# A change to a kernel

A Trainium2 kernel in raw Bass. Each change is traced through the code before it is run; then its result is given, and at the end why.

## The inputs

From the reference program:

~~~python
D_MODEL = 1024
BATCH = 1
SEQ = 256
DEPTH = 2
SSD_EXPAND = 2
SSD_INNER = SSD_EXPAND * D_MODEL
SSD_HEAD_DIM = 64
SSD_HEADS = SSD_INNER // SSD_HEAD_DIM
SSD_GROUPS = 4
SSD_STATE = 128
SSD_CONV = 5
SSD_CHUNK = 128
SSD_CONV_CH = SSD_INNER + 2 * SSD_GROUPS * SSD_STATE
DIFF_HEAD_DIM = 64
DIFF_HEADS = D_MODEL // (2 * DIFF_HEAD_DIM)
DIFF_WIDTH = DIFF_HEADS * 2 * DIFF_HEAD_DIM
Q_BLOCK = 128
ROPE_THETA = 10000.0
MEM_TOKENS = 256
CROSS_HEADS = 4
CROSS_HEAD_DIM = D_MODEL // CROSS_HEADS
CROSS_WIDTH = CROSS_HEADS * CROSS_HEAD_DIM
N_BRANCH = 3
IN_COLS = (SSD_INNER + SSD_CONV_CH + 2 * SSD_HEADS + 4 * DIFF_WIDTH
           + 2 * CROSS_WIDTH + N_BRANCH * D_MODEL)
DEEPNORM_ALPHA = (2 * DEPTH) ** 0.25
DEEPNORM_BETA = (8 * DEPTH) ** -0.25
NORM_EPS = 1e-5
N_META = 16
CONV_GROUPS = 8
CONV_GROUP_DIM = 64
D_CONV = CONV_GROUPS * CONV_GROUP_DIM
CONV_WIDTH = 3
MLA_HEADS = 8
QK_NOPE = 64
QK_ROPE = 32
V_HEAD = 64
Q_LORA = 256
KV_LORA = 128
NEG_INF = -1e30
def setup_inputs(seed=0):
    out = dict(first_inputs(seed))
    for name, value in second_inputs(seed + 1).items():
        if name != "x":
            out[name + "_2"] = value
    return out
def setup_inputs(seed=0):
    import zlib
    import numpy as np
    out = dict(_drawn_inputs(seed))
    spreads = {}
    factors = {'mem': 6.403,
     'conv_b': 8.0,
     'd_skip': 8.0,
     'ssd_norm_w': 8.0,
     'diff_lam': 8.0,
     'diff_norm_w': 8.0,
     'w_mem_kv': 6.037,
     'w_br_cross': 6.103,
     'gate_b': 8.0,
     'ln_g': 3.697,
     'ln_b': 3.611,
     'mix_b_gate_2': 8.0,
     'q_norm_g_2': 8.0,
     'kv_norm_g_2': 8.0}
    for name, (base, spread) in spreads.items():
        noise = np.random.default_rng([zlib.crc32(name.encode()), seed]).standard_normal(out[name].shape)
        drawn = base * np.exp(spread * noise) if base else spread * noise
        out[name] = __import__('jax').numpy.asarray(drawn.astype(out[name].dtype))
    for name, factor in factors.items():
        out[name] = (out[name] * factor).astype(out[name].dtype)
    return out
~~~

## The kernel

This version passes the check below. Parts that the changes do not touch are left out, as marked.

~~~python
import math
from contextlib import ExitStack
import concourse.bass as bass
from concourse import mybir
import numpy as np
F32 = mybir.dt.float32
F32R = mybir.dt.float32r
I32 = mybir.dt.int32
ACT = mybir.ActivationFunctionType
ALU = mybir.AluOpType
AXX = mybir.AxisListType.X
ds = bass.ds
P = 128
D = 1024
KT = D // P
DEPTH = 2
SEQ = 256
META = 16
TOK2 = META + SEQ
TOK_TILES = [(0, 128), (128, 128), (256, 16)]
SSD_INNER, SSD_HEADS, GROUPS, HEADS_PER_GROUP = 2048, 32, 4, 8
Z0, X0 = 0, SSD_INNER
B0 = X0 + SSD_INNER
C0 = B0 + GROUPS * P
DT0 = C0 + GROUPS * P
# ... lines 26 to 30 left out
CONV_TAPS, CONV_TILES = 5, 24
# ... lines 32 to 40 left out
MLA_HEADS, NOPE, ROPE, VH = 8, 64, 32, 64
# ... lines 42 to 45 left out
PB_CONVB, PB_NORM, PB_GATE, PB_LNG, PB_LNB, PB_DNW = 0, 24, 40, 64, 72, 80
PB_ROWS = 81
PA_ROWS = CONV_TAPS * CONV_TILES
PC_LNG, PC_LNB, PC_GATE, PC_CONV, PC_QN, PC_KVN = 0, 24, 48, 64, 76, 78
PC_ROWS = 79
K_ID = 0
# ... lines 52 to 58 left out
K_CAUS = K_SIN2 + TOK2
K_CAUS2 = K_CAUS + 3 * P
K_INV = K_CAUS2 + TOK2
K_EPS = K_INV + 1
K_SIGN = K_EPS + 3
K_SUB = K_SIGN + 1
K_COLS = K_SUB + P
EARLY_LOADS, LATE_LOADS = 7, 13
RAW = 2
PARTS = 4
# ... lines 69 to 75 stand in the diff
A_H, B_H, C_H, D_H = 0, 32, 64, 76
BASE2_Q, BASE2_H = DEPTH * L1_Q, SETUP_H + DEPTH * L1_H
L2_Q, L2_H = 46, 92
# ... lines 79 to 81 left out
SCRATCH = 10368
# ... lines 83 to 92 left out
TWO_PI = 2 * math.pi
C1 = 6.28125
C2 = float(np.float32(np.round((TWO_PI - C1) * 2 ** 20) / 2 ** 20))
C3 = TWO_PI - C1 - C2
MAGIC = 12582912.0
PI_DOWN = 3.1415925
def constants():
# ... lines 100 to 119 left out
    ang = (np.arange(TOK2, dtype=np.float32)[None, :] * inv2[:, None]).astype(np.float32)
    c[:QD, K_COS2:K_COS2 + TOK2] = 1.0
    for h in range(2):
        at = NOPE + h * (ROPE // 2)
# ... lines 124 to 132 left out
def build(nc, a):
    ctx = ExitStack()
    with ctx:
        def sb(name, shape, dt=F32):
            return ctx.enter_context(nc.sbuf_tensor(name, shape, dt))
        def sem(name):
            return ctx.enter_context(nc.semaphore(name))
        def overlaid(name, shape):
            at = -(-nc.sbuf_base // 32) * 32
# ... lines 142 to 145 left out
        const = sb("const", [P, K_COLS])
# ... lines 147 to 149 left out
        mem_hi = sb("mem_hi", [P, KT, SEQ], F32R)
        mem_lo = sb("mem_lo", [P, KT, SEQ], F32R)
        gates, gates_r = overlaid("gates", [P, 6144])
# ... lines 153 to 159 left out
        w_dt = sb("w_dt", [P, DEPTH, KT, 2 * SSD_HEADS])
        w_dt_hi = sb("w_dt_hi", [P, DEPTH, KT, 2 * SSD_HEADS], F32R)
        w_dt_lo = sb("w_dt_lo", [P, DEPTH, KT, 2 * SSD_HEADS], F32R)
        dt_bias = sb("dt_bias_b", [P, DEPTH, 64])
        neg_a = sb("neg_a", [P, DEPTH, 64])
        skip_all = sb("skip_all", [P, DEPTH, SSD_HEADS])
        skip = sb("skip", [P, DEPTH, 16])
        cosT = sb("cosT", [P, SEQ])
        sinT = sb("sinT", [P, SEQ])
# ... lines 169 to 178 left out
        ps = [ctx.enter_context(nc.psum_tensor(f"ps{i}", [P, 512], F32)) for i in range(8)]
        def view(buf, at, n, w):
            return buf[:, at:at + n * w].rearrange("p (n w) -> p n w", w=w)
        ident = const[:, K_ID:K_ID + P]
# ... lines 183 to 209 left out
        class Cut:
            def __init__(self, at=0):
                self.at = at
            def __call__(self, n, w):
                v = view(scratch, self.at, n, w)
                self.at += n * w
                assert self.at <= SCRATCH
# ... lines 217 to 224 stand in the diff
        lam_in = view(gates, 3328, DEPTH, 256)
# ... lines 226 to 232 stand in the diff
        xbc = cut(6, SEQ)
        xbc_t = cut(2, SEQ)
        z_t, z_silu = cut(2, SEQ), cut(4, SEQ)
        x_dt = cut(4, 512)
        cb = cut(1, 768)[:, 0, :]
        y_tmp = cut(1, SEQ)[:, 0, :]
        decay = view(big, 4096, 4, 768)
        dt_x = view(big, 4096, 8, 128)
        cut = Cut()
# ... lines 242 to 250 left out
        cut = Cut(8192)
        part = cut(6, SEQ)
        m_sum = cut(2, SEQ)
        cut = Cut()
        part2, m_sum2 = cut(4, TOK2), cut(2, TOK2)
        cut = Cut()
# ... lines 257 to 260 left out
        cut = Cut()
# ... lines 262 to 266 left out
        s_m, s_m2 = cut(2, 3 * P), cut(2, TOK2)
        p_h, p_h2, pT = view(scratch, 0, 2, 3 * P), view(scratch, 4 * TOK2, 2, TOK2), view(scratch, 8 * TOK2, 2, 432)
        out_tok = view(big, 0, 2, D)
        ident_in = sem("ident_in")
        x_in = [sem(f"x_half_in{h}") for h in range(2)]
        mem_in = [sem(f"mem_half_in{h}") for h in range(2)]
        pos_in = sem("positions_in")
# ... lines 274 to 280 stand in the diff
        lo_ready = sem("weights_lo_ready")
        gd = sem("tile_done")
        gf = [sem(f"bank_free{i}") for i in range(2)]
        out_done = sem("out_done")
        params_in = sem("params_in")
        names = ("idle_ready skip_ready mem_turned mem_ready x_turned xT_ready rows_turned rows_free late_turned late_free dt_hi_ready dt_lo_ready x_hi_ready mem_hi_ready rope_ready x_ready dt_done dt_pre dt_exp a_ready row_done row_hi row_ready cum_ready sel_ready rows_cleared first_tap conv_acc "
# ... lines 287 to 295 left out
        S = {n: sem(n) for n in names.split()}
# ... lines 297 to 305 left out
        def _(sp):
            def const_cols(c, n, s):
                sp.dma_start(const[:, c:c + n], a["constants"][:, c:c + n]).then_inc(s, 16)
            def load(s, dst, src):
                sp.dma_start(dst, src).then_inc(s, 16)
# ... lines 311 to 339 stand in the diff
                    load(late_rows_in, rows_c[at:at + n, :, :], src.rearrange("l b (t p) -> (b t) l p", p=P))
                for at, src in ((PC_QN, a["q_norm_g_2"]), (PC_KVN, a["kv_norm_g_2"])):
                    n = src.shape[1] // P
                    load(late_rows_in, rows_c[at:at + n, :, :], src.rearrange("l (t p) -> t l p", p=P))
                load(late_rows_in, meta_tok[0:META, 0, :], a["meta_tokens_2"])
            def unit(Q, u, l, *pieces):
                slot = slot_of(Q, 2 * u)
                moves = [(raw_at(slot)[:, k0:k0 + nk, c0:c0 + n], wcols(name, l, wk, nk, c, n)) for k0, nk, c0, n, name, wk, c in pieces]
                if turning(Q, 2 * u):
                    sp.wait_ge(lo_ready, 2 * RAW_FREED[2 * Q + u] + LO_CREDIT)
                else:
                    sp.wait_ge(lo_ready, 4 * Q + 2 * u + (LO_CREDIT - 2))
                for dst, src in moves:
                    sp.dma_start(dst, src).then_inc(wr[slot], 16)
# ... lines 354 to 356 left out
            def halves(Q, u, l, name, c, c2):
                unit(Q, u, l, (0, KT, 0, P, name, 0, c), (0, KT, P, P, name, 0, c2))
            for l in range(DEPTH):
                L = l * L1_Q
# ... lines 361 to 379 stand in the diff
                    Q = L + i * 4 + B_Q
                    for u, (name, c) in enumerate((("w_in", DQ0), ("w_in", DK0), ("w_in", DV0), ("w_in", CQ0),
                                                   ("w_mem_kv", 0), ("w_mem_kv", D), ("w_in", DG0), ("w_in", CG0))):
                        cols(Q, u, l, name, c + i * 256)
                with sp.Fori(0, 4) as i:
# ... lines 385 to 398 left out
            with sp.Fori(0, DEPTH) as l:
# ... lines 400 to 405 left out
                with sp.Fori(0, 4) as i:
# ... lines 407 to 409 left out
                    sp.wait_ge(gd, l * (2 * L2_H) + i * 10 + (2 * (BASE2_H + M3_H) - 4))
# ... lines 411 to 414 left out
                    sp.dma_start(w_ukv, wcols("w_ukv_2", l, 0, 1, i * 256, 256)).then_inc(S["mla_weights"], 16)
# ... lines 416 to 422 left out
            sp.wait_ge(S["out_copied_act"], 1)
            sp.dma_start(a["out"][0, 0:P, 0:512], out_tok[:, 0, 0:512]).then_inc(out_done, 16)
            sp.wait_ge(S["out_copied_dve"], 1)
            sp.dma_start(a["out"][0, P:2 * P, 0:512], out_tok[:, 1, 0:512]).then_inc(out_done, 16)
            sp.wait_ge(S["out_copied_act"], 2)
            sp.dma_start(a["out"][0, 0:P, 512:D], out_tok[:, 0, 512:D]).then_inc(out_done, 16)
            sp.wait_ge(S["out_copied_dve"], 2)
            sp.dma_start(a["out"][0, P:2 * P, 512:D], out_tok[:, 1, 512:D]).then_inc(out_done, 16)
            sp.wait_ge(out_done, 64)
        @block.gpsimd
        def _(pool):
            def add_bias(NL, n):
                pool.wait_ge(S["bias_ready"], NL + 1)
                pool.wait_ge(S["x_ready"], NL * KT + KT + KT)
                for o in range(KT):
                    x = xT[:, o, TOK2 - n:TOK2]
# ... lines 439 to 444 stand in the diff
                    pool.drain()
                    pool.tensor_copy(skip[h * 64:(h + 1) * 64, l, :],
                                     skip_all[h * 64:(h + 1) * 64, l, :].rearrange("p (t h) -> p h t", h=2)[:, h, :])
# ... lines 448 to 464 left out
        def _(pe):
# ... lines 466 to 493 left out
            mem = (mem_hi, mem_lo)
# ... lines 495 to 512 left out
            def mean_tiles(NL, n):
                pe.wait_ge(S["x_summed"], NL + 1)
                mm(ps[2][:, 0:n], const[:, K_SUB:K_SUB + P], x_sum[:, 0, 0:n], start=True, stop=True).then_inc(S["mean_done"], 1)
# ... lines 516 to 540 left out
            def idle_products(out, count):
                for j in range(count):
                    mm(out[:, 0:SEQ], idle[:, 0:P], idle, start=True, stop=True)
            def turn_tokens(tok, banks, arrived, turned):
                for b in range(4):
                    if b % 2 == 0:
                        pe.wait_ge(arrived[b // 2], 16)
                    for f in range(2 * b, 2 * b + 2):
                        for t in range(2):
                            m = pe.transpose(banks[b][:, (f % 2) * SEQ + t * P:(f % 2) * SEQ + (t + 1) * P],
# ... lines 551 to 564 stand in the diff
                for rows_x, n in ((rows_a, PA_ROWS), (rows_b, PB_ROWS)):
                    for l in range(DEPTH):
                        m = pe.transpose(ps[5][:, at:at + n], rows_x[0:n, l, :], const[0:n, K_ID:K_ID + n])
                        at += n
                m.then_inc(S["rows_turned"], 1)
            def turn_late():
                pe.wait_ge(late_rows_in, 16 * 7)
# ... lines 572 to 577 left out
            def first_tile():
# ... lines 579 to 584 left out
                    pe.wait_ge(S["x_ready"], j + 1)
                    m = mm(ps[0][:, 0:SEQ], w_hi[:, 0, j, :], x1[1][:, j, :], start=False, stop=(j == KT - 1))
                m.then_inc(gd, 1)
# ... lines 588 to 599 stand in the diff
                        for j in range(KT):
                            xh, xl = [x[:, j, META + t * P:META + (t + 1) * P] for x in (x_hi, x_lo)]
                            wh, wl = [w[:, ds(l, 1), j, :].rearrange("p a c -> p (a c)") for w in (w_dt_hi, w_dt_lo)]
                            mm(out, xh, wh, start=(j == 0), stop=False)
                            mm(out, xh, wl, start=False, stop=False)
                            m = mm(out, xl, wh, start=False, stop=(j == KT - 1))
                        m.then_inc(S["dt_done"], 1)
# ... lines 607 to 620 left out
                for g in range(GROUPS):
                    Q, T, G = L + g * 4 + A_Q, LH + g * 8 + A_H, l * GROUPS + g
                    if g == 0:
                        if l == 0:
# ... lines 625 to 635 stand in the diff
                    if l == g == 0:
                        pe.wait_ge(S["late_free"], 1)
                    pe.wait_ge(S["conv_ready"], G * 6 + 4)
                    for t in range(2):
                        for j in range(4):
                            m = pe.transpose(ps[4 + 3 * t][:, j * P:(j + 1) * P], xbc[:, j, t * P:(t + 1) * P], ident)
# ... lines 642 to 644 left out
                        m = mm(ps[6][:, t * SEQ:(t + 1) * SEQ], xbc[:, 4, t * P:(t + 1) * P], xbc[:, 5, :], start=True, stop=True)
                    m.then_inc(S["cb_done"], 1)
# ... lines 647 to 652 stand in the diff
                        pe.wait_ge(S["rows_cleared"], l + 1)
                    def spread_rows(j):
# ... lines 655 to 785 left out
                def project_out(Q, T, NL, x, n, merged, other_bank=0, heads=2):
                    pe.wait_ge(S["merged_ready"], merged + 3)
# ... lines 788 to 794 left out
                    pe.wait_ge(S["merged_ready"], merged + 4)
# ... lines 796 to 918 left out
        def _(act):
            def fn(out, in_, f, **kw):
                return act.activation(out, in_, f, **kw)
            def copy(out, in_, scale=1.0):
                return act.activation(out, in_, ACT.Copy, scale=scale)
# ... lines 924 to 926 left out
            def split(Q, p):
# ... lines 928 to 933 left out
                copy(w_hi[:, p % PARTS, :, :], raw_at(slot)[:, :, (p % 2) * P:(p % 2 + 1) * P]).then_inc(hi_ready, 1)
# ... lines 935 to 939 left out
            def first_squares(NL, b_col, params, n):
                copy(norm_bias[:, :], params[:, ds(b_col, KT)]).then_inc(S["bias_ready"], 1)
                c = slice(TOK2 - n, TOK2)
                for h in range(2):
                    act.wait_ge(S["centred"], NL * 2 + h + 1)
                    t = slice(2 * h, 2 * h + 2)
                    fn(squares[:, t, 0:n], xT[:, t, c], ACT.Square).then_inc(S["sq_ready"], 1)
            def square(T, o, n):
                act.wait_ge(gf[o % 2], T + o // 2 + 2)
                fn(squares[:, o, 0:n], xT[:, o, TOK2 - n:TOK2], ACT.Square).then_inc(S["sq_ready"], 1)
            def layer_norm(NL, eps, n, last_split, final=False):
                c = slice(TOK2 - n, TOK2)
                act.wait_ge(S["off_done"], NL + 1)
                fn(off2[:, 0:n], ps[4][:, 0:n], ACT.Square).then_inc(S["off_squared"], 1)
                act.wait_ge(S["var_ready"], NL + 1)
                fn(rstd_in[:, 0:n], rstd[:, 0:n], ACT.Sqrt, bias=const[:, K_EPS + eps:K_EPS + eps + 1]).then_inc(S["rstd_ready"], 1)
# ... lines 956 to 958 left out
                for o in range(KT):
                    act.wait_ge(S["ln_scaled"], NL * KT + o + 1)
                    fn(x_hi[:, o, c], xT[:, o, c], ACT.Identity, bias=norm_bias[:, o:o + 1]).then_inc(S["x_hi_ready"], 1)
# ... lines 962 to 973 stand in the diff
            for b in range(4):
                x_first(b)
# ... lines 976 to 978 left out
            at = 0
            for dst, pieces in ((pa_all, ((0, PA_ROWS, 0.5),)),
                                (pb_all, ((PB_CONVB, PB_NORM, 0.5), (PB_NORM, PB_GATE, 1.0), (PB_GATE, PB_LNG, 0.5), (PB_LNG, PB_ROWS, 1.0)))):
                n = dst.shape[2]
                for lo, hi, s in pieces:
# ... lines 984 to 992 stand in the diff
                fn(neg_a[:, :, :], neg_a[:, :, :], ACT.Exp).then_inc(S["nega_exp"], 1)
                copy(head_sel[2 * SSD_HEADS:P, :], const[2 * SSD_HEADS:P, K_ID:K_ID + SSD_HEADS])
                for r in (0, SSD_HEADS):
                    m = copy(head_sel[r:r + SSD_HEADS, :], const[r:r + SSD_HEADS, K_ID + r:K_ID + r + SSD_HEADS])
                m.then_inc(S["sel_ready"], 1)
                act.wait_ge(S["lam_dot"], 1)
                fn(stats[:, 4:8], stats[:, 0:4], ACT.Exp).then_inc(S["lam_exp"], 1)
            def x_copy(b):
                act.wait_ge(S["x_ready"], KT)
                copy(xT[:, 2 * b:2 * b + 2, META:TOK2], pair(x_banks[b])).then_inc(S["xT_ready"], 1)
            def late_copies():
                act.wait_ge(S["late_turned"], 1)
                for lo, hi, s in ((0, PC_GATE, 1.0), (PC_GATE, PC_CONV, 0.5), (PC_CONV, PC_ROWS, 1.0)):
                    copy(pc_all[:, :, lo:hi], ps[4][:, 0:DEPTH * PC_ROWS].rearrange("p (l n) -> p l n", l=DEPTH)[:, :, lo:hi], s)
                meta = ps[4][:, SEQ:SEQ + KT * META].rearrange("p (f s) -> p f s", f=KT)
                copy(xT[:, :, 0:META], meta)
                copy(x_hi[:, :, 0:META], meta).then_inc(S["late_free"], 1)
# ... lines 1010 to 1015 stand in the diff
                for g in range(GROUPS):
                    Q, T, G = L + g * 4 + A_Q, LH + g * 8 + A_H, l * GROUPS + g
                    def conv_tanh(j):
                        act.wait_ge(S["conv_acc"], G * 6 + j + 1)
# ... lines 1020 to 1026 stand in the diff
                        done(T, j)
                        bank = {2: ps[6], 3: ps[5]}.get(j, ps[j % 2]) if g == 0 else ps[j % 2]
                        copy(conv_in[:, j, 2:2 + SEQ], bank[:, 0:SEQ]).then_inc(gf[j % 2], 1)
                        act.drain()
                        first = g * 4 + j if j < 4 else g + 16 + 4 * (j - 4)
# ... lines 1032 to 1037 stand in the diff
                            if j == 1:
                                small_params()
                            if j in (2, 3):
# ... lines 1041 to 1047 stand in the diff
                        done(T, 6 + j)
                        copy(z_silu[:, j, :], ps[j % 2][:, 0:SEQ])
                        if j >= 2:
                            act.wait_ge(S["conv_ready"], G * 6 + j + 3)
# ... lines 1052 to 1063 stand in the diff
                        act.drain()
                    cuts = ((0, 0, slice(0, 256), slice(0, 256)), (0, 1, slice(256, 384), slice(128, 256)),
                            (1, 0, slice(384, 512), slice(256, 384)), (1, 1, slice(512, 768), slice(256, 512)))
                    def decays(j):
                        act.wait_ge(S["bc_done"], G * 8 + j + 1)
                        for d, t, to, of in cuts:
                            at = d * SSD_HEADS + g * HEADS_PER_GROUP + j
# ... lines 1071 to 1075 left out
                        fn(decay[:, j % 4, :], expo[:, j % 2, :], ACT.Exp, scale=-1.0).then_inc(S["decay_ready"], 1)
                    def gate(j):
                        done(T, 10 + j)
                        fn(gate1[:, ds(g * 6 + j, 1), :].rearrange("p a s -> p (a s)"), ps[j % 2][:, 0:SEQ], ACT.Tanh, scale=0.5,
                           bias=pb_[:, ds(l * PB_ROWS + g * 6 + (PB_GATE + j), 1)]).then_inc(gf[j % 2], 1)
                        split(Q, 10 + j + 4)
                    def square_y(p):
# ... lines 1083 to 1085 left out
                        fn(y_sq[:, p % 2, :], y_ssd[:, g * 4 + p, :], ACT.Square).then_inc(S["y_squared"], 1)
# ... lines 1087 to 1101 left out
                def y_first(c):
                    copy(y_hi[:, 4 * c:4 * c + 4, :], y_all[:, 4 * c:4 * c + 4, :]).then_inc(S["y_hi_ready"], 1)
                for i in range(4):
                    Q, T, N = L + i * 4 + B_Q, LH + i * 8 + B_H, l * 4 + i
                    def evac(k, out, scale=1.0):
                        done(T, k)
                        copy(out, ps[k % 2][:, 0:SEQ], scale).then_inc(gf[k % 2], 1)
                    if l == i == 0:
                        dt_weights(1)
                    def rotate(pair):
# ... lines 1112 to 1114 left out
                        for r in range(0, P, DIFF_DIM // 2):
                            to = r ^ (DIFF_DIM // 2)
                            act.dma_start(qk[to:to + DIFF_DIM // 2, t, :], qk_raw[r:r + DIFF_DIM // 2, t, :]).then_inc(rot_in[pair], 16)
# ... lines 1118 to 1140 left out
                    if i == 0:
                        act.wait_ge(S["ssq_done"], l + 1)
                        copy(rs_ssd[:, 0, :], ps[7][:, 0:SEQ]).then_inc(S["ssd_sum"], 1)
# ... lines 1144 to 1154 left out
                    for h in range(2):
                        act.wait_ge(S["mix_turned"], N * 2 + h + 1)
                        copy(p_mixT[h].rearrange("p a b -> p (a b)"), ps[6 + h][:, :]).then_inc(S["mixT_ready"], 1)
                    for e in range(2):
                        done(T, 12 + e)
                        fn(dg[:, e, :], ps[e][:, 0:SEQ], ACT.Tanh, scale=0.5).then_inc(S["dg_tanh"], 1)
# ... lines 1161 to 1167 left out
                    fn(cg_t[:, 0, :], ps[0][:, 0:SEQ], ACT.Tanh, scale=0.5).then_inc(S["cg_tanh"], 1)
                    split(Q, 18)
                    act.wait_ge(S["pv_done"], N + 1)
                    fn(o_sq, ps[2][:, :], ACT.Square).then_inc(S["o_squared"], 1)
                    act.wait_ge(S["cturned"], N + 1)
                    copy(pcT.rearrange("p a b -> p (a b)"), ps[5][:, :]).then_inc(S["cT_ready"], 1)
# ... lines 1174 to 1176 left out
                    fn(cg_t[:, 1, :], ps[1][:, 0:SEQ], ACT.Tanh, scale=0.5).then_inc(S["cg_tanh"], 1)
# ... lines 1178 to 1183 left out
                    fn(o_rs, o_rs2, ACT.Sqrt).then_inc(S["o_rsq"], 1)
                    if i == 0:
                        fn(rs_ssd[:, 1, :], rs_ssd[:, 0, :], ACT.Sqrt, scale=1.0 / SSD_INNER,
                           bias=const[:, K_EPS + 2:K_EPS + 3]).then_inc(S["ssd_rs"], 1)
                for i in range(4):
# ... lines 1189 to 1200 left out
                    copy(x_hi[:, ds(i * 2, 2), META:TOK2], m_sum).then_inc(S["merged_hi"], 1)
# ... lines 1202 to 1211 left out
            def feed_forward(f, Q, T, NL, b_col, size, final=False):
                def hidden_hi(i, j):
                    act.wait_ge(gf[j], T + i * 2 + 3)
                    copy(h_hi[:, ds(i * 2 + j, 1), 0:size].rearrange("p a s -> p (a s)"), ff_h[:, j, 0:size]).then_inc(S["h_hi_ready"], 1)
                for j in range(2):
                    done(T, j)
                    fn(ff_t[:, j, 0:size], ps[j][:, 0:size], ACT.Tanh, scale=0.5).then_inc(S["ff_tanh"], 1)
# ... lines 1219 to 1224 left out
                with act.Fori(1, FT // 2) as i:
                    for j in range(2):
                        done(T + i * 2, j)
                        fn(ff_t[:, j, 0:size], ps[j][:, 0:size], ACT.Tanh, scale=0.5).then_inc(S["ff_tanh"], 1)
# ... lines 1229 to 1249 left out
            for l in range(DEPTH):
# ... lines 1251 to 1254 left out
                def evac(T, k, out, scale=1.0, m=P, bank=None):
                    done(T, k)
                    copy(out, (bank or ps[k % 2])[0:m, 0:TOK2], scale).then_inc(gf[k % 2], 1)
# ... lines 1258 to 1262 left out
                fn(lat_sq, lat_raw, ACT.Square).then_inc(S["lat_squared"], 1)
# ... lines 1264 to 1269 left out
                fn(lat_rs[:, 0:2, :], lat_rs[:, 0:2, :], ACT.Sqrt).then_inc(S["lrs_ready"], 1)
# ... lines 1271 to 1275 left out
                for i in range(4):
                    Q, T, N = L + i + M3_Q, LH + i * 5 + M3_H, l * 4 + i
                    def gate(j):
                        done(T, 6 + j)
                        fn(gate2[:, i * 4 + j, 0:size], ps[j % 2][:, 0:size], ACT.Tanh, scale=0.5,
                           bias=pc_[:, ds(row + i * 4 + (PC_GATE + j), 1)]).then_inc(gf[j % 2], 1)
                    for h in range(2):
                        done(T, h)
                        copy(q_head[0:QD, h, :], ps[h][0:QD, 0:TOK2], MLA_SCALE)
                        copy(q_rot[NOPE:QD, h, :], ps[h][QD:P, 0:TOK2], MLA_SCALE).then_inc(gf[h], 1)
# ... lines 1286 to 1288 left out
                    copy(v2_tok[:, 0, :], ps[0][:, 0:2 * VH]).then_inc(gf[0], 1)
                    done(T, 5)
                    copy(v2_tok[:, 1, :], ps[1][:, 0:2 * VH])
                    copy(v2_tok[0:META, 2, :], ps[1][0:META, 2 * VH:4 * VH]).then_inc(gf[1], 1)
# ... lines 1293 to 1295 left out
                    for h in range(2):
# ... lines 1297 to 1300 left out
                        fn(p_h2[0:META, h, :], s_m2[0:META, h, :], ACT.Exp, bias=stats[0:META, 34 + 3 * h:35 + 3 * h],
                           accum_out=stats[0:META, 40 + 3 * h:41 + 3 * h]).then_inc(S["p2_ready"], 1)
                    for h in range(2):
# ... lines 1304 to 1306 left out
                        copy(pT[0:META, h, 2 * TOK2 - P:2 * TOK2 - P + META],
                             ps[6 + h][0:META, 2 * TOK2 - P:2 * TOK2 - P + META]).then_inc(S["p2T_ready"], 1)
# ... lines 1309 to 1315 left out
                    copy(y2_hi[:, ds(i + 4, 1), :].rearrange("p a s -> p (a s)"), ps[2][:, 0:TOK2]).then_inc(S["mla_hi"], 1)
                    split(Q, 7)
                for q in range(4):
# ... lines 1319 to 1322 left out
                    copy(x_hi[:, 2 * q:2 * q + 2, TOK2 - size:TOK2], m_sum2[:, :, 0:size]).then_inc(S["merged_hi"], 1)
# ... lines 1324 to 1334 left out
            def out_copy(k):
                act.wait_ge(S["out_turned"], k + 1)
                copy(out_tok[:, k % 2, (k // 2) * 512:(k // 2 + 1) * 512], out_bank[k][:, :]).then_inc(S["out_copied_act"], 1)
            for o in range(KT):
                act.wait_ge(S["ln_scaled"], (4 * DEPTH - 1) * KT + o + 1)
                fn(xT[:, o, META:TOK2], xT[:, o, META:TOK2], ACT.Identity, bias=norm_bias[:, o:o + 1]).then_inc(S["x_out"], 1)
# ... lines 1341 to 1343 left out
        def _(v):
            tt, ts, stt = v.tensor_tensor, v.tensor_scalar, v.scalar_tensor_tensor
# ... lines 1346 to 1354 left out
            def wide(x, n):
                return x.unsqueeze(1).to_broadcast([x.shape[0], n, x.shape[1]])
            def split(Q, p):
                v.wait_ge(hi_ready, 4 * Q + p + 1)
                tt(w_lo[:, p % PARTS, :, :], raw_at(slot_of(Q, p))[:, :, (p % 2) * P:(p % 2 + 1) * P], wh_f[:, p % PARTS, :, :],
                   ALU.subtract).then_inc(lo_ready, 1)
# ... lines 1361 to 1391 stand in the diff
                tt(x_lo[:, t, META:TOK2], pair(x_banks[b]), xh_f[:, t, META:TOK2], ALU.subtract).then_inc(S["x_ready"], 2)
            for b in range(4):
# ... lines 1394 to 1397 left out
            def dt_weights(l):
                v.wait_ge(S["dt_hi_ready"], l + 1)
                tt(w_dt_lo[:, l, :, :], w_dt[:, l, :, :], w_dt_hi[:, l, :, :].bitcast(F32), ALU.subtract).then_inc(S["dt_lo_ready"], 1)
            def lam_products():
                v.wait_ge(params_in, 16 * 4)
# ... lines 1403 to 1419 left out
            def sum_tile(T, NL, o, scale, n, third=None):
# ... lines 1421 to 1424 left out
                if o < SUB:
                    stt(xT[:, o, c], xT[:, o, c], scale, p, ALU.mult, ALU.add).then_inc(gf[o % 2], 1)
# ... lines 1427 to 1434 left out
            def centre(NL, scale, n):
# ... lines 1436 to 1439 left out
                for h in range(2):
                    t = xT[:, 2 * h:2 * h + 2, c]
                    tt(t, t, wide(ps[2][:, 0:n], 2), ALU.subtract).then_inc(S["centred"], 1)
# ... lines 1443 to 1454 left out
            def layer_norm(NL, g_col, b_col, params, n, last_split, final=False):
# ... lines 1456 to 1462 left out
                def lower(o):
                    v.wait_ge(S["x_hi_ready"], NL * KT + KT + o + 1)
                    stt(x_lo[:, o, c], xT[:, o, c], params[:, ds(b_col + o, 1)], xh_f[:, o, c], ALU.add,
                        ALU.subtract).then_inc(S["x_ready"], 1)
# ... lines 1467 to 1469 left out
                tt(rstd[:, 0:n], ps[3][:, 0:n], off2[:, 0:n], ALU.subtract).then_inc(S["var_ready"], 1)
# ... lines 1471 to 1497 left out
                lower(5)
                scaled(7)
# ... lines 1500 to 1506 stand in the diff
                    bias_l = flat(dt_bias[:, ds(l, 1), :])
                    for t in range(2):
# ... lines 1509 to 1511 left out
                    stt(dt_x[:, 1, :], dt_x[:, 0, :], -1.0, dt_x[:, 0, :], ALU.mult, ALU.min).then_inc(S["dt_pre"], 1)
# ... lines 1513 to 1540 left out
                for g in range(GROUPS):
# ... lines 1542 to 1552 left out
                    def conv_silu(j):
                        v.wait_ge(S["conv_tanh"], G * 6 + j + 1)
                        stt(xbc[:, j, :], xbc_t[:, j % 2, :], 1.0, xbc[:, j, :], ALU.add, ALU.mult).then_inc(S["conv_ready"], 1)
                    def z_silu_tile(j):
                        read(T, 6 + j)
                        stt(z_silu[:, j, :], (z_t if j < 2 else xbc_t)[:, j % 2, :], 1.0, z_silu[:, j, :], ALU.add, ALU.mult)
# ... lines 1559 to 1568 stand in the diff
                    split(Q, 10)
                    split(Q, 11)
                    split(Q, 12)
                    if g == 0:
                        v.wait_ge(S["row_hi"], l + 1)
                        tt(cum_rows[SSD_HEADS:2 * SSD_HEADS, :], ps[3][0:SSD_HEADS, :], cum_rows[0:SSD_HEADS, :].bitcast(F32),
                           ALU.subtract).then_inc(S["row_ready"], 1)
                    for t in range(2):
                        v.wait_ge(S["xs_turned"], G * 2 + t + 1)
                        for d in range(2):
                            first = d * SSD_HEADS + g * HEADS_PER_GROUP
                            dt_wide = dt_tok[:, t, first:first + HEADS_PER_GROUP].unsqueeze(2).to_broadcast([P, HEADS_PER_GROUP, 64])
# ... lines 1581 to 1586 stand in the diff
                    tt(cb[:, 384:512], ps[6][:, 0:128], ml[:, P:2 * P], ALU.mult)
                    tt(cb[:, 512:768], ps[6][:, 256:512], ml, ALU.mult)
                    v.drain()
# ... lines 1590 to 1614 left out
                if l == 0:
                    v.wait_ge(S["rope_ready"], 1)
# ... lines 1617 to 1619 left out
                    v.wait_ge(S["xT_ready"], 4)
                def y_rest(c):
                    v.wait_ge(S["y_hi_ready"], l * 8 + c + 1)
                    t = slice(4 * c, 4 * c + 4)
                    tt(y_lo[:, t, :], y_all[:, t, :], y_hi[:, t, :].bitcast(F32), ALU.subtract).then_inc(S["y_split"], 1)
# ... lines 1625 to 1627 left out
                for i in range(4):
# ... lines 1629 to 1671 left out
                    def silu_gate(k, e, t_buf, out, ready):
                        v.wait_ge(S[ready], N * 2 + e + 1)
                        stt(out[:, e, :], t_buf[:, e, :], 1.0, ps[k % 2][:, 0:SEQ], ALU.add, ALU.mult).then_inc(gf[k % 2], 1)
# ... lines 1675 to 1708 left out
                    stt(flat(y_cross[:, ds(i * 2, 2), :]), ps[4][:, :], 0.5, flat(cg_s), ALU.mult, ALU.mult).then_inc(S["cross_ready"], 1)
# ... lines 1710 to 1713 left out
                for i in range(4):
# ... lines 1715 to 1735 left out
                    tt(x_lo[:, ds(i * 2, 2), META:TOK2], m_sum, xh_f[:, ds(i * 2, 2), META:TOK2], ALU.subtract).then_inc(S["merged_ready"], 1)
# ... lines 1737 to 1747 left out
            def feed_forward(f, Q, T, NL, g_col, b_col, size, final=False):
                def gated(i, j):
                    v.wait_ge(S["ff_tanh"], f * FT + i * 2 + j + 1)
                    stt(ff_g[:, j, 0:size], ff_t[:, j, 0:size], 1.0, ps[j][:, 0:size], ALU.add, ALU.mult).then_inc(gf[j], 1)
# ... lines 1752 to 1934 left out
~~~

## The check

Each version is built for the chip and then run in the instruction-level simulator with its race detector on. The run must end, and the outputs must be finite and agree with the reference within bounds. A version can fail by a data race, a semaphore race, a deadlock, NaN or inf, wrong values, a read of memory that it has not written, or a refusal by the build. The simulator fills memory that was never written with NaN and refuses most reads of bytes that still belong to an earlier tile.

## Change 1, to the kernel above

~~~diff
--- before.py
+++ after.py
@@ -69,7 +69,7 @@
 UNIT_INC = 32
 LO_CREDIT = 3
 WARM = 30
-WARM_MEM, WARM_X, WARM_W = 4, 4, 8
+WARM_X, WARM_W = 8, 8
 SETUP_H = 0
 L1_Q, L1_H = 42, 80
 A_Q, B_Q, C_Q, D_Q = 0, 16, 32, 40
@@ -217,8 +217,7 @@
                 return v
         cut = Cut()
         x_tok = cut(2, D)
-        cut = Cut(SCRATCH - 2 * D)
-        mem_tok = cut(2, D)
+        mem_tok = view(gates, 4096, 2, D)
         idle = gates[:, 0:SEQ]
         meta_tok = view(gates, 1536, 1, D)
         rows_a, rows_b, rows_c = [view(gates, 2560 + 256 * n, DEPTH, P) for n in range(3)]
@@ -226,7 +225,6 @@
         ang, red = view(gates, 3840, 1, SEQ), view(gates, 4096, 4, SEQ)
         pos_i = gates[:, 5120:5120 + SEQ].bitcast(I32)
         x_banks = (ps[2], ps[3], ps[4], ps[7])
-        mem_banks = (ps[5], ps[6], ps[0], ps[1])
         cut = Cut()
         conv_in = cut(6, SEQ + 4)
         expo = view(scratch, 0, 2, 768)
@@ -274,7 +272,7 @@
         tabs_in = sem("tabs_in")
         rows_in = sem("conv_rows_in")
         late_rows_in = sem("late_rows_in")
-        w_dt_in = sem("w_dt_in")
+        w_dt_in = [sem(f"w_dt_in{l}") for l in range(DEPTH)]
         rot_in = [sem("q_rotated_in"), sem("k_rotated_in")]
         wr = [sem(f"weights_in{i}") for i in range(RAW + 1)]
         hi_ready = sem("weights_hi_ready")
@@ -311,29 +309,24 @@
             def spread(src):
                 return src.unsqueeze(0).to_broadcast([P, src.shape[0]])
             const_cols(K_ID, P, ident_in)
-            load(pos_in, pos_i, spread(a["positions"][0]))
-            const_cols(K_INV, 5, pos_in)
-            for src, dst, s in ((a["mem"][0], mem_tok, mem_in), (a["x"][0], x_tok, x_in)):
+            def tokens_in(src, dst, s):
                 for h in range(2):
                     c = slice(h * (D // 2), (h + 1) * (D // 2))
                     sp.dma_start(dst[:, :, c], src.rearrange("(t p) d -> p t d", p=P)[:, :, c]).then_inc(s[h], 16)
-            def early_params():
-                load(rows_in, rows_a[0:PA_ROWS, :, :], a["conv_w"].rearrange("l k (t p) -> (k t) l p", p=P))
-                for at, src in ((PB_CONVB, a["conv_b"]), (PB_NORM, a["ssd_norm_w"]), (PB_LNG, a["ln_g"]),
-                                (PB_LNB, a["ln_b"]), (PB_DNW, a["diff_norm_w"])):
-                    n = src.shape[1] // P
-                    load(rows_in, rows_b[at:at + n, :, :], src.rearrange("l (t p) -> t l p", p=P))
-                load(rows_in, rows_b[PB_GATE:PB_GATE + 24, :, :], a["gate_b"].rearrange("l b (t p) -> (b t) l p", p=P))
+            tokens_in(a["x"][0], x_tok, x_in)
+            def step_weights(l):
+                load(w_dt_in[l], w_dt[:, l, :, :], a["w_in"][l].rearrange("(k p) c -> p k c", p=P)[:, :, DT0:DT0 + 64])
+            def step_params():
+                load(pos_in, pos_i, spread(a["positions"][0]))
+                const_cols(K_INV, 5, pos_in)
+                step_weights(0)
+                for dst, src in ((neg_a, a["a_log"]), (dt_bias, a["dt_bias"])):
+                    load(params_in, dst.rearrange("p l n -> p (l n)"), spread(src.rearrange("l d h -> (l d h)")))
+                load(params_in, skip_all.rearrange("p l n -> p (l n)"), spread(a["d_skip"].rearrange("l h -> (l h)")))
+                load(params_in, lam_in.rearrange("p l n -> p (l n)"), spread(a["diff_lam"].rearrange("l a b -> (l a b)")))
             def late_params():
                 const_cols(P, K_INV - P, tabs_in)
                 const_cols(K_SUB, P, tabs_in)
-                for l in range(DEPTH):
-                    load(w_dt_in, w_dt[:, l, :, :], a["w_in"][l].rearrange("(k p) c -> p k c", p=P)[:, :, DT0:DT0 + 64])
-                    if l == 0:
-                        for dst, src in ((neg_a, a["a_log"]), (dt_bias, a["dt_bias"])):
-                            load(params_in, dst.rearrange("p l n -> p (l n)"), spread(src.rearrange("l d h -> (l d h)")))
-                        load(params_in, skip_all.rearrange("p l n -> p (l n)"), spread(a["d_skip"].rearrange("l h -> (l h)")))
-                        load(params_in, lam_in.rearrange("p l n -> p (l n)"), spread(a["diff_lam"].rearrange("l a b -> (l a b)")))
                 for at, src in ((PC_LNG, a["ln_g_2"]), (PC_LNB, a["ln_b_2"]), (PC_GATE, a["mix_b_gate_2"]),
                                 (PC_CONV, a["conv_w_2"])):
                     n = src.shape[1] * src.shape[2] // P
@@ -361,19 +354,20 @@
                 for g in range(GROUPS):
                     Q = L + g * 4 + A_Q
                     cols(Q, 0, l, "w_in", X0 + g * 512)
-                    if l == g == 0:
-                        early_params()
                     cols(Q, 1, l, "w_in", X0 + 256 + g * 512)
                     if l == g == 0:
+                        step_params()
+                    if g == 0 and l:
+                        sp.wait_ge(S["merged_ready"], l * 4)
+                    halves(Q, 2, l, "w_in", B0 + g * P, C0 + g * P)
+                    if l == g == 0:
                         late_params()
-                    if g == 0:
-                        if l == 0:
-                            sp.wait_ge(S["mem_ready"], 4)
-                        else:
-                            sp.wait_ge(S["merged_ready"], l * 4)
-                    halves(Q, 2, l, "w_in", B0 + g * P, C0 + g * P)
                     cols(Q, 3, l, "w_in", Z0 + g * 512)
                     cols(Q, 4, l, "w_in", Z0 + 256 + g * 512)
+                    if l == g == 0:
+                        sp.wait_ge(S["rope_ready"], 1)
+                        tokens_in(a["mem"][0], mem_tok, mem_in)
+                        step_weights(1)
                     for j in range(3):
                         cols(Q, 5 + j, l, "w_in", GL0 + 256 * j + g * 768)
                 for i in range(4):
@@ -439,6 +433,30 @@
                     m = pool.tensor_tensor(x, x, norm_bias[:, o:o + 1].to_broadcast([P, n]), ALU.add)
                 m.then_inc(S["x_full"], 1)
             pool.memset(idle, 0.0).then_inc(S["idle_ready"], 1)
+            pts, ptt = pool.tensor_scalar, pool.tensor_tensor
+            pool.wait_ge(pos_in, 32)
+            an = ang[:, 0, :]
+            pool.tensor_copy(red[:, 2, :], pos_i)
+            pool.drain()
+            pts(an, red[:, 2, :], const[:, K_INV:K_INV + 1], None, ALU.mult)
+            pool.drain()
+            pts(red[:, 2, :], an, 1.0 / TWO_PI, MAGIC, ALU.mult, ALU.add)
+            pool.drain()
+            pts(red[:, 3, :], red[:, 2, :], -MAGIC, None, ALU.add)
+            for c in (C1, C2, C3):
+                pool.drain()
+                pts(red[:, 1, :], red[:, 3, :], -c, None, ALU.mult)
+                pool.drain()
+                ptt(an, red[:, 1, :], an, ALU.add)
+            pool.drain()
+            pts(red[:, 0, :], an, PI_DOWN, -PI_DOWN, ALU.min, ALU.max)
+            pts(red[:, 2, :], an, math.pi / 2, -TWO_PI, ALU.is_gt, ALU.mult)
+            pool.drain()
+            pts(red[:, 1, :], an, math.pi / 2, None, ALU.add)
+            pool.drain()
+            ptt(red[:, 1, :], red[:, 1, :], red[:, 2, :], ALU.add)
+            pool.drain()
+            pts(red[:, 1, :], red[:, 1, :], PI_DOWN, -PI_DOWN, ALU.min, ALU.max).then_inc(S["angles_ready"], 1)
             pool.wait_ge(params_in, 16 * 4)
             for l in range(DEPTH):
                 for h in range(2):
@@ -551,14 +569,18 @@
                                              tok[:, t, f * P:(f + 1) * P], ident)
                     m.then_inc(S[turned], 1)
             pe.wait_ge(S["idle_ready"], 1)
-            idle_products(ps[7], WARM_MEM)
+            idle_products(ps[7], WARM_X)
             pe.wait_ge(ident_in, 16)
-            turn_tokens(mem_tok, mem_banks, mem_in, "mem_turned")
-            idle_products(ps[7], WARM_X)
             turn_tokens(x_tok, x_banks, x_in, "x_turned")
-            pe.wait_ge(S["mem_ready"], 1)
             idle_products(ps[5], WARM_W)
-            pe.wait_ge(S["mem_ready"], 4)
+            def turn_mem(b):
+                pe.wait_ge(mem_in[b // 2], 16)
+                if b:
+                    pe.wait_ge(S["mem_ready"], b)
+                for f in range(2 * b, 2 * b + 2):
+                    for t in range(2):
+                        m = pe.transpose(ps[5][:, (f % 2) * SEQ + t * P:(f % 2) * SEQ + (t + 1) * P], mem_tok[:, t, f * P:(f + 1) * P], ident)
+                m.then_inc(S["mem_turned"], 1)
             def turn_rows():
                 pe.wait_ge(rows_in, 16 * EARLY_LOADS)
                 at = 0
@@ -588,12 +610,11 @@
                 turn_rows()
                 proj(0, 0, 1, 1, x1)
                 proj(0, 0, 2, 2, x1, own=ps[6])
-                pe.wait_ge(S["xT_ready"], 2)
-                pe.wait_ge(tabs_in, 32)
             tri_le, tri_ge = mu[:, 0:P], ml[:, P:2 * P]
             for l in range(DEPTH):
                 L, LH = l * L1_Q, l * L1_H + SETUP_H
                 def dt_tiles():
+                    pe.wait_ge(S["xT_ready"], 2)
                     pe.wait_ge(S["dt_lo_ready"], l + 1)
                     for t in range(2):
                         out = ps[2 + t][:, 0:64]
@@ -625,11 +646,15 @@
                             first_tile()
                         else:
                             first_three(Q, T, x1, l * KT, SEQ)
-                        dt_tiles()
+                            dt_tiles()
                     for k in range(3 if g == 0 else 0, 9):
                         if l == g == 0 and k == 3:
                             pe.wait_ge(S["rows_free"], 1)
+                        if l == 0 and g == 1 and k in (0, 2, 4, 6):
+                            turn_mem(k // 2)
                         proj(Q, T, k, k, x1, own=ps[5] if g == 0 and k == 3 else None)
+                        if l == g == 0 and k == 4:
+                            dt_tiles()
                         if l == g == 0 and k == 5:
                             pe.wait_ge(S["xT_ready"], 4)
                             turn_late()
@@ -647,6 +672,7 @@
                     if g == 0:
                         for k in range(9, 9 + 1):
                             proj(Q, T, k, k, x1)
+                        pe.wait_ge(tabs_in, 32)
                         cumulate()
                         pe.wait_ge(S["cum_ready"], l + 1)
                         pe.wait_ge(S["row_ready"], l + 1)
@@ -962,12 +988,21 @@
             taps, pb_, pc_ = [t[:, :, :].rearrange("p l n -> p (l n)") for t in (pa_all, pb_all, pc_all)]
             def pair(bank):
                 return bank[:, :].rearrange("p (f s) -> p f s", f=2)
-            for b in range(4):
+            def load(s, dst, src):
+                act.dma_start(dst, src).then_inc(s, 16)
+            load(rows_in, rows_a[0:PA_ROWS, :, :], a["conv_w"].rearrange("l k (t p) -> (k t) l p", p=P))
+            for at, src in ((PB_CONVB, a["conv_b"]), (PB_NORM, a["ssd_norm_w"]), (PB_LNG, a["ln_g"]),
+                            (PB_LNB, a["ln_b"]), (PB_DNW, a["diff_norm_w"])):
+                n = src.shape[1] // P
+                load(rows_in, rows_b[at:at + n, :, :], src.rearrange("l (t p) -> t l p", p=P))
+            load(rows_in, rows_b[PB_GATE:PB_GATE + 24, :, :], a["gate_b"].rearrange("l b (t p) -> (b t) l p", p=P))
+            def mem_copy(b):
                 act.wait_ge(S["mem_turned"], b + 1)
-                copy(mem_hi[:, 2 * b:2 * b + 2, :], pair(mem_banks[b])).then_inc(S["mem_hi_ready"], 1)
-            act.wait_ge(S["angles_ready"], 1)
-            fn(sinT[:, :], red[:, 0, :], ACT.Sin, scale=const[:, K_SIGN:K_SIGN + 1])
-            fn(cosT[:, :], red[:, 1, :], ACT.Sin).then_inc(S["rope_ready"], 1)
+                copy(mem_hi[:, 2 * b:2 * b + 2, :], pair(ps[5])).then_inc(S["mem_hi_ready"], 1)
+            def rope_tables():
+                act.wait_ge(S["angles_ready"], 1)
+                fn(sinT[:, :], red[:, 0, :], ACT.Sin, scale=const[:, K_SIGN:K_SIGN + 1])
+                fn(cosT[:, :], red[:, 1, :], ACT.Sin).then_inc(S["rope_ready"], 1)
             def x_first(b):
                 act.wait_ge(S["x_turned"], b + 1)
                 copy(x_hi[:, 2 * b:2 * b + 2, META:TOK2], pair(x_banks[b])).then_inc(S["x_hi_ready"], 2)
@@ -984,9 +1019,8 @@
                     m = copy(dst[:, :, lo:hi], ps[5][:, at:at + DEPTH * n].rearrange("p (l n) -> p l n", l=DEPTH)[:, :, lo:hi], s)
                 at += DEPTH * n
             m.then_inc(S["rows_free"], 1)
-            act.wait_ge(tabs_in, 32)
             def dt_weights(l):
-                act.wait_ge(w_dt_in, 16 * DEPTH)
+                act.wait_ge(w_dt_in[l], 16)
                 copy(w_dt_hi[:, l, :, :], w_dt[:, l, :, :]).then_inc(S["dt_hi_ready"], 1)
             def small_params():
                 act.wait_ge(params_in, 16 * 4)
@@ -1010,6 +1044,8 @@
             x_copy(0)
             x_copy(1)
             dt_weights(0)
+            rope_tables()
+            act.wait_ge(S["idle_ready"], 1)
             for l in range(DEPTH):
                 L, LH = l * L1_Q, l * L1_H + SETUP_H
                 turned_layers = l + 1
@@ -1020,7 +1056,7 @@
                         if j >= 2:
                             act.wait_ge(S["conv_ready"], G * 6 + j - 1)
                         fn(xbc_t[:, j % 2, :], xbc[:, j, :], ACT.Tanh).then_inc(S["conv_tanh"], 1)
-                    zeros = view(const, K_CAUS2, 6, 2)
+                    zeros = view(gates, 0, 6, 2) if l == g == 0 else view(const, K_CAUS2, 6, 2)
                     copy(conv_in[:, :, 0:2], zeros)
                     copy(conv_in[:, :, 2 + SEQ:4 + SEQ], zeros)
                     for j in range(6):
@@ -1032,6 +1068,8 @@
                         fn(xbc[:, j, :], conv_in[:, j, 0:SEQ], ACT.Identity, scale=taps[:, ds(l * PA_ROWS + first, 1)],
                            bias=pb_[:, ds(l * PB_ROWS + first + PB_CONVB, 1)]).then_inc(S["first_tap"], 1)
                         split(Q, j + 4)
+                        if l == 0 and g == 1 and j in (0, 2, 4):
+                            mem_copy(j // 2)
                         if j:
                             conv_tanh(j - 1)
                         if l == g == 0:
@@ -1041,7 +1079,7 @@
                                 x_copy(j)
                             if j == 5:
                                 late_copies()
-                        if g == 0 and j == 2:
+                        if g == 0 and j == (2 if l else 4):
                             act.wait_ge(S["dt_pre"], l + 1)
                             fn(dt_x[:, 2, :], dt_x[:, 1, :], ACT.Exp).then_inc(S["dt_exp"], 1)
                     def z_tile(j):
@@ -1052,12 +1090,15 @@
                         fn((z_t if j < 2 else xbc_t)[:, j % 2, :], ps[j % 2][:, 0:SEQ], ACT.Tanh, scale=0.5).then_inc(gf[j % 2], 1)
                         split(Q, 6 + j + 4)
                     z_tile(0)
+                    if l == 0 and g == 1:
+                        mem_copy(3)
                     conv_tanh(5)
                     z_tile(1)
                     z_tile(2)
                     if g == 0:
                         z_tile(3)
                     if g == 0:
+                        act.wait_ge(tabs_in, 32)
                         act.wait_ge(S["row_done"], l + 1)
                         copy(cum_rows[0:SSD_HEADS, :], ps[3][0:SSD_HEADS, :]).then_inc(S["row_hi"], 1)
                         copy(cum_tok[:, :, :].rearrange("p t h -> p (t h)"), ps[2][:, 0:2 * 64]).then_inc(S["cum_ready"], 1)
@@ -1361,31 +1402,12 @@
             for s in (gf[0], gf[1], S["att_ready"], S["cross_ready"], S["mla_ready"]):
                 v.sem_inc(s, 1)
             v.sem_inc(lo_ready, LO_CREDIT)
-            v.wait_ge(pos_in, 32)
-            an = ang[:, 0, :]
-            v.tensor_copy(red[:, 2, :], pos_i)
-            v.drain()
-            ts(an, red[:, 2, :], const[:, K_INV:K_INV + 1], None, ALU.mult)
-            v.drain()
-            ts(red[:, 2, :], an, 1.0 / TWO_PI, MAGIC, ALU.mult, ALU.add)
-            v.drain()
-            ts(red[:, 3, :], red[:, 2, :], -MAGIC, None, ALU.add)
-            for c in (C1, C2, C3):
-                v.drain()
-                stt(an, red[:, 3, :], -c, an, ALU.mult, ALU.add)
-            v.drain()
-            ts(red[:, 0, :], an, PI_DOWN, -PI_DOWN, ALU.min, ALU.max)
-            ts(red[:, 2, :], an, math.pi / 2, -TWO_PI, ALU.is_gt, ALU.mult)
-            v.drain()
-            stt(red[:, 1, :], an, math.pi / 2, red[:, 2, :], ALU.add, ALU.add)
-            v.drain()
-            ts(red[:, 1, :], red[:, 1, :], PI_DOWN, -PI_DOWN, ALU.min, ALU.max).then_inc(S["angles_ready"], 1)
             def pair(bank):
                 return bank[:, :].rearrange("p (f s) -> p f s", f=2)
-            for b in range(4):
+            def mem_rest(b):
                 v.wait_ge(S["mem_hi_ready"], b + 1)
                 t = slice(2 * b, 2 * b + 2)
-                tt(mem_lo[:, t, :], pair(mem_banks[b]), mem_hi[:, t, :].bitcast(F32), ALU.subtract).then_inc(S["mem_ready"], 1)
+                tt(mem_lo[:, t, :], pair(ps[5]), mem_hi[:, t, :].bitcast(F32), ALU.subtract).then_inc(S["mem_ready"], 1)
             def x_rest(b):
                 v.wait_ge(S["x_hi_ready"], 2 * b + 2)
                 t = slice(2 * b, 2 * b + 2)
@@ -1500,7 +1522,6 @@
                 lower(6)
                 lower(7)
                 last_split()
-            v.wait_ge(tabs_in, 32)
             for l in range(DEPTH):
                 L, LH = l * L1_Q, l * L1_H + SETUP_H
                 def dt_exponent():
@@ -1559,10 +1580,14 @@
                     for j in range(6):
                         conv(j)
                         split(Q, j + 4)
+                        if l == 0 and g == 1 and j in (0, 2, 4):
+                            mem_rest(j // 2)
                         if j:
                             conv_silu(j - 1)
-                        if g == 0 and j == 1:
+                        if g == 0 and j == (1 if l else 3):
                             dt_exponent()
+                    if l == 0 and g == 1:
+                        mem_rest(3)
                     conv_silu(5)
                     if g == 0:
                         dt_softplus()
@@ -1581,6 +1606,7 @@
                             m = tt(x_dt[:, 2 * d + t, :].rearrange("p (h c) -> p h c", c=64),
                                    ps[4 + 3 * t][:, :].rearrange("p (h c) -> p h c", c=64), dt_wide, ALU.mult)
                     m.then_inc(S["xdt_ready"], 1)
+                    v.wait_ge(tabs_in, 32)
                     v.wait_ge(S["cb_done"], G + 1)
                     tt(cb[:, 0:256], ps[6][:, 0:256], mu, ALU.mult)
                     tt(cb[:, 256:384], ps[6][:, 384:512], mu[:, 0:P], ALU.mult)
~~~

### Trace

1. The diff, hunk by hunk.
- Constants: `WARM_MEM` goes and `WARM_X` becomes 8.
- Views: `mem_tok` moves from the scratch tail to gates columns 4096..6143. `mem_banks` is removed. `w_dt_in` becomes one semaphore per layer.
- SP: x tokens load first. The row loads leave. `step_params`, `late_params`, the mem load and `step_weights(1)` are placed between the weight units of l=g=0. The `mem_ready` wait goes.
- Pool: computes the rotary angles in `ang`/`red`.
- PE: `turn_mem` runs in l=0, g=1 through ps[5]. `dt_tiles` moves after k=4 in layer 0. The `xT_ready` and `tabs_in` waits move.
- ACT: issues the row loads, runs `rope_tables` before the loop, takes zeros from gates, runs `mem_copy` in g=1, waits for `dt_pre` at j=4, and waits for `tabs_in` later.
- DVE: loses the angles, runs `mem_rest` in g=1, runs `dt_exponent` at j=3, and waits for `tabs_in` before the masks.

2. Gates columns. `idle` is 0..255, `meta_tok` 1536..2559, rows 2560..3327, `lam_in` 3328..3839, `ang` 3840..4095, `red` 4096..5119, `pos_i` 5120..5375. `mem_tok` covers all of `red` and `pos_i`. Can the mem DMA land while they are read? SP runs `sp.wait_ge(S["rope_ready"], 1)` first. That increment sits on the cosine, after the sine on the same ACT queue. Both follow `angles_ready`, which follows the drained Pool reads of `pos_i`. This overlap is ordered.

3. Can gate writes reach `mem_tok` early? `gate1` tile g*6+j holds 256 columns. g=0 covers 0..1535, g=1 covers 1536..3071, g=2 covers 3072..4607. The first overlap is tile 16, at g=2, j=4. The last read is `turn_mem(3)` before k=6 of g=1, and ACT's `done` wait for a g=2 tile follows it on PE. Closed.

4. The old SP wait `mem_ready >= 4` stood before unit 2. The old `mem_tok` occupied scratch 8320..10367. The slot mapping is left out, but mem tokens no longer occupy any scratch. `x_tok` keeps columns 0..2047. For l=1, `merged_ready >= 4` remains. No mem reader is exposed by this removal.

5. SP progress. Units 0 and 1 use the credit of 3. `step_params` follows with no wait, so positions, w_dt[0] and four parameter loads are issued. `params_in` reaches 64, matching `16 * 4`. ACT issues conv_w, five loads of the tuple, and gate_b: seven, matching `EARLY_LOADS`. The rope wait later on SP depends on ACT before its loop, which depends on Pool and `pos_in`, both issued already. No cycle here. `late_params` still gives tabs_in two increments, 32.

6. Pool arithmetic. Every dependent step has a drain between, including each pass of the C1, C2, C3 loop. The write of `red[:,0]` and that of `red[:,2]` both read only `an`, and a drain follows. All operands are SBUF, so the PSUM ban does not apply. Does the split of the fused form change values? Multiply and add are now separate instructions. The constants are reduced-precision pieces, so k*C1 and k*C2 stay exact for small k and only C3's tiny product rounds. `(an + pi/2) + red2` keeps its order. `const[:, K_INV]` arrives under the awaited `pos_in`, 32. K_SIGN is in the same five columns and reaches ACT through `angles_ready`.

7. Zeros. `view(gates, 0, 6, 2)` reads columns 0..11, written by `pool.memset(idle, 0.0)`. ACT waits for `idle_ready` before the loop. ACT's own later gate tile 0 overwrites them, after drains and `done` waits. For g>=1 zeros come from K_CAUS2, and ACT has waited for `tabs_in` in g=0. Closed.

8. Other `tabs_in` users. PE waits immediately before `cumulate()`. DVE waits before `tt(cb[:, 0:256], ps[6][:, 0:256], mu, ALU.mult)`. `head_sel` uses only identity columns. No printed table read precedes its wait; some DVE lines of g=0 are left out.

9. Opening PSUM use. ps[0] and ps[1] no longer hold mem tokens, so the first tiles need no mem wait. ps[6] for k=2 has no earlier user. ps[5] takes idle products, then the rows, and k=3 waits for `rows_free`. ps[2] and ps[3] hold x. `dt_tiles` now waits `xT_ready >= 2`, after `x_copy(0)` and `x_copy(1)`, which themselves wait for DVE through `x_ready`, KT. ps[4] waits for `xT_ready` 4 at k=5.

10. Can the moved `dt_tiles` deadlock? ACT j=3 reads tile 3 and runs `x_copy(3)`. DVE j=3 runs conv(3), split 7, `conv_silu(2)`, then waits for the dt products. PE reaches them after k=4, whose weight pieces were split at j=0 and whose `bank` wait was met at j=2. ACT at j=4 copies tile 4, splits 8, serves `conv_tanh(3)`, and then waits for `dt_pre`. DVE supplies it without ACT j=4. PE needs `dt_lo_ready` 1; ACT's half precedes the loop, while DVE's call is left out and was needed equally early before. Layer 1 keeps j=1 and j=2. No cycle is visible.

11. `turn_mem` in g=1, T fixed.
- b=0: PE before k=0, `mem_copy(0)` at ACT j=0, `mem_rest(0)` at DVE j=0.
- b=1: before k=2, waits `mem_ready` 1. DVE j=0 needs only PE k=0.
- b=2: before k=4, waits 2, supplied at j=2, which needs k=2.
- b=3: before k=6, waits 3, supplied at j=4, which needs k=4. `mem_copy(3)` follows `z_tile(0)`, which waits for k=6, so PE has passed `turn_mem(3)`. `mem_rest(3)` needs nothing from ACT after that.

Each reuse of ps[5] between mem pieces waits for the DVE read, which itself followed the ACT read. The two readers never overlap.

12. Is ps[5] free at `turn_mem(0)`? With b=0 only `mem_in[0]` is waited for. The g=0, k=3 tile there was evacuated by ACT j=3. The head products of g=0 stand in lines 655 to 785, so their banks and waits are left out. If the last y product sat in ps[5] unread, this would race. The printed lines use 4, 6 and 7 for the transposes and C·B, and do not settle ps[5]. This stays the open risk.

13. After `turn_mem(3)`, who protects ps[5] and `mem_lo`? The printed PE wait `conv_ready >= G*6+4` is met by `conv_silu(3)`, before `mem_rest(3)`, but it guards only ps[4] and ps[7]. `conv_silu(5)` is behind `mem_rest(3)` on DVE's strict FIFO, and the C·B product reads xbc 5, so it needs that count; its wait lies in left-out lines. Phase B reads of mem come well after that. `mem_copy(3)` is ordered through `mem_hi_ready`.

14. w_dt per layer: `act.wait_ge(w_dt_in[l], 16)` has one load per semaphore. Layer 1's load is issued in g=0 and read at l=i=0 of phase B. Closed, and without counting across two loads in flight.

15. Weighing. No printed line fails. The riskiest new access whose order is visible is the mem DMA over `red`, closed by the `rope_ready` wait. The remaining doubt is the unprinted state of ps[5] at g=1, k=0, which would be a data race. The forecast is a pass, with that reservation.

Verdict before the run: it passes the check (chance of passing: 69 in 100).

### Result

The version passed the check. It also gave the right result on a Trainium2 chip.

## Why change 1 passed

A near version failed with a data race:

~~~text
RaceCondition: Single-core race (core 0)
WRITE(gates) without proper synchronization with prior op WRITE(gates) that updates late_rows_in to 16, but this WRITE only waited on late_rows_in >= 0. Both are SDMA packets (numbered per (queue, engine) ring, over the whole run, in the order their producers registered them): prior is packets on HWDGE queue of SP (qSPDynamicHW) engines 0,1,2,3,4,5,6,7,8,9,10,11 (#18 on engine 0); current is packets on HWDGE queue of Activation (qActDynamicHW) engines 0,1,2,3,4,5,6,7,8,9,10,11 (#7 on engine 0): different DMA queues, and nothing but a waited semaphore orders packets across queues. Remedy: wait  [cut]
[cut]
~~~

From that version to this one:

~~~diff
--- before.py
+++ after.py
@@ -997,13 +997,4 @@
                 load(rows_in, rows_b[at:at + n, :, :], src.rearrange("l (t p) -> t l p", p=P))
             load(rows_in, rows_b[PB_GATE:PB_GATE + 24, :, :], a["gate_b"].rearrange("l b (t p) -> (b t) l p", p=P))
-            def late_rows():
-                for at, src in ((PC_LNG, a["ln_g_2"]), (PC_LNB, a["ln_b_2"]), (PC_GATE, a["mix_b_gate_2"]),
-                                (PC_CONV, a["conv_w_2"])):
-                    n = src.shape[1] * src.shape[2] // P
-                    load(late_rows_in, rows_c[at:at + n, :, :], src.rearrange("l b (t p) -> (b t) l p", p=P))
-                for at, src in ((PC_QN, a["q_norm_g_2"]), (PC_KVN, a["kv_norm_g_2"])):
-                    n = src.shape[1] // P
-                    load(late_rows_in, rows_c[at:at + n, :, :], src.rearrange("l (t p) -> t l p", p=P))
-                load(late_rows_in, meta_tok[0:META, 0, :], a["meta_tokens_2"])
             def mem_copy(b):
                 act.wait_ge(S["mem_turned"], b + 1)
@@ -1053,5 +1044,4 @@
             x_copy(0)
             x_copy(1)
-            late_rows()
             dt_weights(0)
             rope_tables()
~~~

Moving the row loads to the ACT queue leaves one place easy to break: the same bytes of a row block must not be written from two queues unless a waited semaphore orders the two. `rows_a` and `rows_b` are now loaded only by ACT, seven loads for `pe.wait_ge(rows_in, 16 * EARLY_LOADS)`. `rows_c` and `meta_tok` stay only in SP's `late_params`: 4 + 2 + 1 = 7 loads for `pe.wait_ge(late_rows_in, 16 * 7)`.

The near version kept these and also called `late_rows()` on ACT, which wrote the same bytes. The message reports two writes of `gates` from the SP and Activation queues, with only `late_rows_in >= 0` waited on. The pair is likely the two `ln_g_2` loads. The prior packet takes `late_rows_in` to 16, the first late load. Both use engines 0 to 11, as a 24-row block gives by the Trainium skill's rule for how many engines a DMA uses. ACT's #7 would follow seven early loads numbered from 0.

The rule is in the message: only a waited semaphore orders packets across queues. The Trainium skill's DMA page also makes the completion semaphore the ordering a kernel has. Fourteen loads would also let the count of 112 be met by a mix of both sets. Deleting `late_rows` removes both hazards.

The trace in hindsight. The forecast was right. Step 2 closed the most visible new overlap, the mem DMA over `red`, through `rope_ready`; step 5 counted the early row loads, but no step asked who writes `rows_c`.

Step 1 is too broad in "The row loads leave". Only the seven early row loads leave SP; the seven late loads, 112 on `late_rows_in`, stay in `late_params`. They stay there in the near version too; what separates the two versions is that ACT no longer issues a second set of them.

Steps 3, 8, 10, 12 and 13 rested partly on left-out lines: the `gate1` mapping, some DVE reads, DVE's `dt_weights` call, the last user of ps[5], and the wait before the C·B product. The pass settles the doubts of steps 12 and 13 for the simulator's race check. The chip run shows only a right result.

To carry over. When loads move from one issuing queue to another, list for every destination all DMAs that write it, check that the old copy is gone or that a waited semaphore orders the two, and recount the loads against the reader's threshold.
